# A change to a kernel

A Trainium2 kernel in raw Bass. Each change is traced through the code before it is run; then its result is given, and at the end why.

## The inputs

From the reference program:

~~~python
D_MODEL = 2048
BATCH = 1
SEQ = 256
DEPTH = 1
PE_DIM = 256
MIX_WIDTH = D_MODEL
ML_WIDTH = MIX_WIDTH // 2
ML_HEADS = 4
ML_DV = ML_WIDTH // ML_HEADS
ML_DQK = ML_DV // 2
ML_QK = ML_HEADS * ML_DQK
ML_CONV = 4
ML_CHUNK = 64
HG_WIDTH = MIX_WIDTH - ML_WIDTH
HG_EXPAND = 128
HG_HEADS = HG_WIDTH // HG_EXPAND
HG_DV = HG_WIDTH // HG_HEADS
HG_FDIM = HG_HEADS * HG_EXPAND
HG_CHUNK = 64
EPS = 1e-6
SPLIT_SIZES = (ML_QK, ML_QK, ML_WIDTH, ML_WIDTH, ML_WIDTH, ML_HEADS, ML_HEADS,
               HG_FDIM, HG_FDIM, HG_WIDTH, HG_WIDTH)
IN_COLS = sum(SPLIT_SIZES)
PLE_DIM = 256
CHUNK = 128
SGU_GROUPS = 8
SGU_GROUP_DIM = 128
SGU_WIDTH = SGU_GROUPS * SGU_GROUP_DIM
SB_HEADS = 8
SB_HEAD_DIM = 128
SB_WIDTH = SB_HEADS * SB_HEAD_DIM
Q_BLOCK = 128
FFN_HIDDEN = ((8 * D_MODEL + 3 * 256 - 1) // (3 * 256)) * 256
IN_COLS_2 = 2 * SGU_WIDTH + 3 * SB_WIDTH + 2 * D_MODEL
_drawn_inputs = setup_inputs
def setup_inputs(seed=0):
    out = dict(first_inputs(seed))
    for name, value in second_inputs(seed + 1).items():
        if name != "x":
            out[name + "_2"] = value
    return out
def setup_inputs(seed=0):
    import zlib
    import numpy as np
    out = dict(_drawn_inputs(seed))
    spreads = {}
    factors = {'conv_b': 8.0,
     'ml_b_i': 64.0,
     'ml_norm_w': 5.791,
     'hg_norm_w': 3.029,
     'pe_norm_w': 6.096,
     'sgu_norm_g_2': 5.029,
     'q_norm_g_2': 8.0,
     'k_norm_g_2': 8.0,
     'ple_norm_g_2': 25.233,
     'b_s_2': 2.701}
    for name, (base, spread) in spreads.items():
        noise = np.random.default_rng([zlib.crc32(name.encode()), seed]).standard_normal(out[name].shape)
        drawn = base * np.exp(spread * noise) if base else spread * noise
        out[name] = __import__('jax').numpy.asarray(drawn.astype(out[name].dtype))
    for name, factor in factors.items():
        out[name] = (out[name] * factor).astype(out[name].dtype)
    return out
~~~

## The kernel

This version passes the check below. Parts that the changes do not touch are left out, as marked.

~~~python
from contextlib import ExitStack
import concourse.bass as bass
from concourse import mybir
F32 = mybir.dt.float32
F32R = mybir.dt.float32r
I32 = mybir.dt.int32
ACT = mybir.ActivationFunctionType
ALU = mybir.AluOpType
AX = mybir.AxisListType
P = 128
D = 2048
KD = D // P
S = 256
T = S // P
COLS = 512
PK = 2
RAW = 8
RING = 4
EPS = 1e-6
ML_HEADS, ML_DQK, ML_DV, ML_TAPS = 4, 128, 256, 4
ML_W = ML_HEADS * ML_DV
HG_E = 128
SB_D = 128
PE_DIM = 256
FFN = 5632
MQ, MK, MV, MO, MZ, MI = 0, 512, 1024, 2048, 3072, 4096
HQ, HF, HI, HG = 4104, 5128, 6152, 7176
U2, S2, Q2, K2, V2, GA2, GB2 = 0, 1024, 2048, 3072, 4096, 5120, 7168
A_COLS = [HF, HQ, HI, HF + 512, HQ + 512, HI + 512, HG, MQ, MK, MV, MV + 512, HG + 512, MZ, MZ + 512, MO, MO + 512]
E1_COLS = [Q2, Q2 + 512, K2, K2 + 512, V2, V2 + 512, S2, S2 + 512, U2, U2 + 512]
HIDDEN = FFN // COLS
ROUND = 24
C_NORM, C_PE, C_ATTN, C_FFN, C_PLE, C_LB, C_CONVW = 0, 16, 32, 48, 64, 80, 96
C_CONVB, C_QN, C_KN, C_BS, C_MIX, C_FW, C_END = 128, 136, 137, 138, 146, 162, 178
LEVELS = [128 >> n for n in range(8)]
LAST_TILES = [(t, slice(h * S, (h + 1) * S)) for t in range(T) for h in range(2)]
A_TRANSPOSED = (0, 1, 3, 4, 7, 8)
A_GATED = (6, 11, 12, 13, 14, 15)
HG_START = (23, 49)
X_SQUARES = 11
ATT_START = (35, 55)
MERGE_FIRST = [("gA", 0), ("uA", 0)]
MERGE_LAST = [("uA", 3), ("uB", 3)]
MERGE_S = [1, 2, 3]
M_GROUPS = len(MERGE_S)
MERGED_AT = (2, 4, 6)
BLOCKS = [
# ... lines 48 to 71 stand in the diff
S_LEAD = 2
SUM_STEP = 5.2
SUMS_UPTO = {"hB0": 46, "hB1": 72, "hA": 101, "h1": 163, "f1": 198, "qk0": 205, "qk1": 213, "qk2": 221, "qk3": 229,
             "s0": 253, "s1": 261, "ffn": 275}
class Plan:
    def __init__(self):
        phases = [("A", [8] * 16), ("C", [8] * 4), ("DP", [1] * 4), ("D", [8] * 4), ("E1", [8] * 10)]
        self.slabs, self.first, self.g = [], {}, 0
        for name, counts in phases:
            self.first[name] = len(self.slabs)
            for n in counts:
                self.slabs.append(list(range(self.g, self.g + n)))
                self.g += n
        self.g_plan = self.g
        self.slot = {}
        self.loaded = {}
        self.loads = []
        self.last_use = {q: max(g for g in range(self.g_plan) if g % RAW == q) for q in range(RAW)}
        self.count = {("pair", q): len(range(q, self.g_plan // 2, RAW // 2)) - 1 for q in range(RAW // 2)}
        self.ffn = []
        self.s_at = {}
        self.after = {}
        self.block_end = []
        self.pending = {}
        self.ffn_slab = {}
        self.halves, self.g_block = 0, None
        self.half = {}
        self.plan_merge()
        self.plan_ffn()
        self.loads.sort(key=lambda x: (x[0], x[1]))
# ... lines 102 to 107 stand in the diff
    def plan_merge(self):
        self.first["E2"] = len(self.slabs)
        self.pair = 0
        for u in MERGE_FIRST:
            for x in self.unit(*u):
                self.add_std(x, 4)
        self.pair = 0
        for c in range(M_GROUPS):
            self.add_block(c)
        self.plan_s_loads(range(M_GROUPS))
        self.g_last = self.g
        self.pair = 0
        for u in MERGE_LAST:
            for x in self.unit(*u):
                self.add_std(x, 4)
        self.first["G"] = len(self.slabs)
        self.merge, self.ffn = self.ffn, []
        self.g_out = self.g
        for j in range(4):
            for x in self.unit("wo", j):
                self.add_std(x, 4)
        self.ffn = []
        for q in range(4):
            self.loads.append((self.g_last + 2 * q, self.g_out + 8 * q + 8, "resid", q, None))
        self.loads.append((self.g_out + 8, self.g_out + 24, "p", 0, None))
    def plan_ffn(self):
# ... lines 134 to 140 stand in the diff
        for c in range(M_GROUPS, S_GROUPS):
            self.add_block(c)
# ... lines 143 to 149 stand in the diff
        self.first["J"] = len(self.slabs)
        for q in range(4):
            for x in self.unit("gate2", 0, q):
                self.add_std(x, 4)
        self.tail = [x[1:] for x in self.ffn if x[1] >= self.g_tail]
        self.ffn = [x for x in self.ffn if x[1] < self.g_tail]
    def add_block(self, c):
        std = [x for u in BLOCKS[c][1] for x in self.unit(*u)]
        done = 0
# ... lines 159 to 165 stand in the diff
        assert done == 28
        self.block_end.append(self.g - 1)
    def add_std(self, x, pairs):
        role, j, q, p = x
        if p == 0:
            self.ffn_slab[role, j, q] = len(self.slabs)
            self.slabs.append([])
        n = self.ffn_slab[role, j, q]
        self.slabs[n].append(self.g)
        self.ffn.append(("std", self.g, n, role, j, q, p))
        if (p if role != "ple" else q) % 2 == 0:
            self.pending[role == "ple"] = (self.g, self.pair % pairs)
            self.pair += 1
        else:
            g0, pair = self.pending[role == "ple"]
            self.count["pair", pair] += 1
            free = max(self.last_use[2 * pair], self.last_use[2 * pair + 1])
            for i, g in enumerate((g0, self.g)):
                self.slot[g] = 2 * pair + i
                self.loaded[g] = (pair, 16 * self.count["pair", pair])
                self.last_use[2 * pair + i] = g
            self.loads.append((free, g0, "pair", pair, (role, j, q - 1, p) if role == "ple" else (role, j, q, p - 1)))
# ... lines 188 to 194 stand in the diff
        n = self.halves
        for c in groups:
            at = lambda i: self.s_at[(c, *S_ORDER[i])]
            for h in range(2):
                free = {0: self.g_plan + 9, M_GROUPS: self.g_block}.get(c)
                free = self.s_at[c - 1, "M4", 2 * h + 1] if free is None else free
                self.loads.append((free, self.s_at[c, "M1", 2 * h], "r1", h, c))
                self.loads.append((self.s_at[c, "M1", 2 * h + 1], self.s_at[c, "M5", 2 * h], "fifth", h, c))
            for i, (m, q) in enumerate(S_ORDER):
                for what, first, last in (("b21", "M2", "M2"), ("b22", "M6", "M3"), ("seventh", "M7", "M7")):
                    if m == first:
                        slot = RAW // 2 + n % 4
                        need = at(i - S_LEAD if m == "M6" else i)
                        self.loads.append((self.last_use[slot], need, "half", slot, (c, what, q)))
                        self.half[c, what, q] = (slot, 16 * (n // 4 + 1))
                        self.last_use[slot] = self.s_at[c, last, q]
                        n += 1
        self.halves = n
def plan_aux():
    names = []
    def two(name, *key):
        names.extend((name, *key, i) for i in range(2))
    two("tr", 0)
    two("tr", 1); two("diag", 0)
    names.extend(("level", 0, n) for n in range(6))
    two("tr", 3)
    names.extend(("level", 0, n) for n in range(6, 8))
    names.append(("flip", 0))
    two("tr", 4); two("pv", 0); two("diag", 1)
    names.extend(("level", 1, n) for n in range(8))
    two("tr", 7)
    names.append(("flip", 1))
    two("pv", 1); two("tr", 8)
    names.extend([("gates", 0), ("gatesT", 0), ("gtr", 0), ("atr", 0), ("bc", 0), ("bc", 1)])
    names.extend(("st", h) for h in range(4))
    names.extend(("mpv", h, t) for h in range(4) for t in range(2))
    names.extend(("yT", i) for i in (4, 5, 6, 7, 0, 1, 2, 3))
    names.extend(("hD", i) for i in range(8))
    names.extend(("hE", i) for i in range(8))
    two("tr2", 0); two("tr2", 1); two("tr2", 2)
    for b in range(2):
        names.extend(("z", b, h) for h in range(4))
        if b == 0:
            two("tr2", 3)
        names.extend(("tail", b, h) for h in range(4))
# ... lines 240 to 247 left out
def two_blocks_kernel(nc, A, out):
    PLAN = Plan()
    SLABS, FIRST, S_AT = PLAN.slabs, PLAN.first, PLAN.s_at
    AUX = plan_aux()
    ctx = ExitStack()
    with ctx:
# ... lines 254 to 308 left out
        gate = [sb(f"gate{i}", [P, T, COLS]) for i in range(2)]
# ... lines 310 to 359 left out
        ple = sb("ple", [P, T, D], at=rd)
# ... lines 361 to 388 left out
        SUM_AT = [int(24 + SUM_STEP * i) for i in range(int(116 // SUM_STEP) + 1)] + [144 + 8 * i for i in range(7)]
        SUM_AT += [199 + int(5.4 * i) for i in (0, 1, 2, 3, 8, 9, 10, 11, 12, 13)]
        SUM_AT += [PLAN.g_plan + 1 + 4 * i for i in range(4)]
        SUM_AT += [PLAN.g_out + 11 + 6 * i for i in range(4 * S_GROUPS - len(SUM_AT))]
# ... lines 393 to 412 left out
        def slab_made(eng, n, i=0):
            eng.wait_ge(piece_used, SLABS[n][-1] + 1 + i * ROUND)
        def slab_taken(eng, n, i=0):
            eng.wait_ge(acc_free[n % 2], n // 2 + 1 + i)
        out_k = lambda role, j, p: (4 * j + p * PK) if role == "out1" else 4 * j[p // 2] + p % 2 * PK
# ... lines 418 to 451 left out
        def s_columns(c, half):
            j = BLOCKS[c][0] * COLS
            return ("w_in_2", (GA2, GB2)[half] + j) if c < M_GROUPS else ("w_ffn_in_2", (FFN, 0)[half] + j)
        def s_done(eng, c, m):
            eng.wait_ge(piece_used, S_AT[c, m, 3] + 1)
        def std_at(role, j, q, p):
            return SLABS[PLAN.ffn_slab[role, j, q]][p]
        def slab_end(role, j, q=0):
            return SLABS[PLAN.ffn_slab[role, j, q]][-1]
        FILL_AT = [PLAN.after[c, t] for c, t, *_ in FILLS]
        def fills_before(g, bank):
            return max([0] + [f + 1 for f, at in enumerate(FILL_AT) if at < g and FILLS[f][4] == bank])
        S_J = [None] * M_GROUPS + [j for j, _ in BLOCKS[M_GROUPS:]]
        STD_J = [j for j in range(HIDDEN) if j not in S_J]
        hid_of = lambda c: MERGE_A[MERGE_S[c]] if c < M_GROUPS else (*hid_s, hid_std)[HID_S[c - M_GROUPS]]
        MERGE_A = {0: gate[0], 1: merge_h[0], 2: gate[0], 3: merge_h[1]}
        MERGE_B = {0: merge_gate, 1: gate[1], 2: merge_gate, 3: gate[1]}
        second_of = lambda c: MERGE_B[MERGE_S[c]] if c < M_GROUPS else gate[1]
        MERGE_TO = {0: merged, 1: merge_h[0], 2: gate[0], 3: merge_h[1]}
# ... lines 471 to 478 left out
        def filled(eng, j, h):
            eng.wait_ge(sem("tr_taken"), 1 + [x[2:4] for x in FILLS].index((j, h)))
        def fill_place(f):
            c, _, _, _, b = FILLS[f]
# ... lines 483 to 485 left out
        def fill_dst(x, f):
            _, _, j, h, _ = FILLS[f]
            return hidT[HID_T[j]][x][:, 2 * h:2 * h + 2, :]
        def tail_end(q):
            return SLABS[PLAN.ffn_slab["out1", OUT_LAST, q]][-1]
        def pieces(n, count):
            return [(g, s, p) for s in range(n, n + count) for p, g in enumerate(SLABS[s])]
# ... lines 493 to 496 left out
        POWS = [("x", T), ("hB0", 8), ("hB1", 8), ("hA", 8), ("h1", T), ("f1", T), ("f2", T), ("qk0", 8), ("qk1", 8),
                ("qk2", 8), ("qk3", 8), ("s0", 8), ("s1", 8), ("ffn", T), ("ple", T)]
# ... lines 499 to 505 left out
        def _(sp):
            piece = [0]
            copied = [0]
            def copies_for_sums(g):
                while copied[0] < len(SUM_AT) and SUM_AT[copied[0]] <= g:
# ... lines 511 to 573 left out
            def load_ffn(free, to, pair, what):
                role, j, q, p = what
                if role == "ple":
                    src = two_short("w_ple_2", q)
                else:
                    if role in ("out", "out1"):
                        w, c, k = "w_ffn_out_2", q * COLS, out_k(role, j, p)
                    else:
                        w, c, k = {"gate": ("w_ffn_in_2", j * COLS, p * PK), "up": ("w_ffn_in_2", FFN + j * COLS, p * PK),
# ... lines 583 to 589 left out
            def load_r1(free, h, c):
# ... lines 591 to 594 left out
                if c == M_GROUPS:
# ... lines 596 to 608 left out
            for free, need, kind, to, what in PLAN.loads:
# ... lines 610 to 618 left out
                if kind == "resid":
                    sp.wait_ge(lo_ready, free + 1)
                    sp.wait_ge(piece_used, S_AT[M_GROUPS - 1, "M3", 3] + 1)
# ... lines 622 to 640 left out
        def _(pool):
# ... lines 642 to 660 left out
            link(pool.affine_select(out=strict[:, :], in_=ones[:, 0:P], compare_op=ALU.is_gt, fill=0.0, base=0,
                                    pattern=[[1, P]], channel_multiplier=-1))
            link(pool.affine_select(out=later[:, :], in_=ones[:, 0:P], compare_op=ALU.is_gt, fill=0.0, base=0,
                                    pattern=[[-1, P]], channel_multiplier=1))
            link(pool.affine_select(out=sel[:, :, :], in_=sel[:, :, :], compare_op=ALU.not_equal, fill=1.0, base=0,
                                    pattern=[[-1, 4], [0, P]], channel_multiplier=1))
            link(pool.affine_select(out=flip[:, :], in_=flip[:, :], compare_op=ALU.not_equal, fill=1.0, base=-(P - 1),
                                    pattern=[[1, P]], channel_multiplier=1))
            for n, s in enumerate(LEVELS[1:]):
                for t, (first, sign) in enumerate(((0, 1), (P - 1, -1))):
                    m = lmask[:, n, t, :].rearrange("p (n s) -> p n s", s=s)
                    link(pool.affine_select(out=m, in_=m, compare_op=ALU.is_ge, fill=0.0, base=first,
                                            pattern=[[-2 * s, 64 // s], [0, s]], channel_multiplier=sign))
            settle()
            for n, s in enumerate(LEVELS[1:]):
                for t, (first, sign) in enumerate(((0, 1), (P - 1, -1))):
                    m = lmask[:, n, t, :].rearrange("p (n s) -> p n s", s=s)
                    link(pool.affine_select(out=m, in_=m, compare_op=ALU.is_ge, fill=0.0, base=s - 1 - first,
                                            pattern=[[2 * s, 64 // s], [0, s]], channel_multiplier=-sign))
            link(pool.memset(minus_half[:, :], -0.5))
            settle()
            pool.sem_inc(sem("consts_ready"), 1)
            added = [0]
            def add_in_dram(upto):
                while added[0] < upto:
                    i = added[0]
                    added[0] += 1
                    pool.wait_ge(piece_used, SUM_AT[i])
                    pool.wait_ge(sem(f"copied{i % 4}"), 16 * (i // 4 + 1))
                    pool.dma_start(summed[i], sum_terms(i)[1], accum_op=ALU.add, max_dma_last_dim=8192)\
                        .then_inc(sem(f"summed{i % 4}"), 16)
            for i, (name, n) in enumerate(POWS):
                add_in_dram(len([g for g in SUM_AT if g <= SUMS_UPTO.get(name, 0)]))
                if name == "qk0":
                    pool.wait_ge(sem("ws_loaded"), 16)
                    pool.affine_select(out=wsT[:, :, :], in_=wsT[:, :, :], compare_op=ALU.is_ge, fill=0.0, base=0,
                                       pattern=[[0, 8], [1, P]], channel_multiplier=-1).then_inc(sem("ws_masked"), 1)
                if name in ("ffn", "ple"):
                    for c in range(M_GROUPS) if name == "ffn" else range(M_GROUPS, S_GROUPS):
                        add_in_dram(len([g for g in SUM_AT if g < S_AT[c, "M6", 0]]))
                        for m, (what, before) in S_DMA.items():
                            for q in range(4):
                                pool.wait_ge(lo_ready, S_AT[c, before, q] + 1)
                                pool.dma_start(r1[:, q], s_weights(c, what, q), accum_op=ALU.add).then_inc(sem(f"r1_added{q}"), 16)
                if name == "ffn":
                    add_in_dram(len(SUM_AT))
                pool.wait_ge(pow_in, i + 1)
                pool.tensor_tensor(rstd[:, i, 0:n], var[:, i, 0:n], minus_half[:, 0:n], ALU.pow).then_inc(pow_out, 1)
        @block.scalar
        def _(act):
            steps = [0]
            gates = [0]
            def link(ins):
                steps[0] += 1
                ins.then_inc(sem("act_step"), 1)
                act.wait_ge(sem("act_step"), steps[0])
            def split_hi(g, i=0):
                if g < RAW:
                    act.wait_ge(first_loaded[g], 16)
                elif g < PLAN.g_plan:
                    act.wait_ge(raw_loaded[g // 2 % (RAW // 2)], 16 * (g // RAW) + i * (16 * ROUND // RAW))
                else:
                    pair, count = PLAN.loaded[g]
                    act.wait_ge(raw_loaded[pair], count)
                if g >= RING:
                    act.wait_ge(piece_used, g - RING + 1 + i * ROUND)
                act.activation(whi[:, g % RING], raw_piece(g), ACT.Copy).then_inc(hi_ready, 1)
            def act_split(u, dst, c0, gain=None, n=2):
                aux_filled(act, u)
                for c in range(n):
                    ins = act.activation(dst[0][:, c0 + c, :], bank(u)[:, c * S:(c + 1) * S], ACT.Copy,
                                         scale=1.0 if gain is None else gain[:, c0 + c:c0 + c + 1])
                ins.then_inc(split_hi_done, 1)
            def x_hi(i):
                act.wait_ge(sem(f"x_first{i}"), 16)
                for k in range(2 * i, 2 * i + 2):
                    ins = act.activation(actA[0][:, k, :], x_T[:, k, :], ACT.Copy, scale=x_gain[:, k:k + 1])
                ins.then_inc(sem("x_hi"), 1)
            def four_hi(dst):
                act.activation(dst, aux[:, :, 0:S], ACT.Copy).then_inc(split_hi_done, 1)
            def squares(src, dst):
                link(act.activation(junk[:, 0:src.shape[-1]], src, ACT.Square, accum_out=dst))
            def gated(n, func, r, buf=None, i=0):
                slab_made(act, n, i)
                powered(act, r) if r in SLOT else act.wait_ge(sem("r_e_ready"), 1)
                buf = gate[gates[0] % 2] if buf is None else buf
                gates[0] += 1
                for t in range(T):
                    scale = r_tok(r, t) if r in SLOT else r_e[:, t:t + 1]
                    ins = act.activation(buf[:, t, :], acc2(n)[:, t, :], func, scale=scale)
                ins.then_inc(gate_ready, 1)
            def gelu(n, dst):
# ... lines 753 to 765 left out
            for s in range(16):
                for p in range(8):
# ... lines 768 to 775 left out
                    else:
                        split_hi(SLABS[FIRST["A"] + s][p])
# ... lines 778 to 851 left out
            for s in range(4):
                for p in range(8):
                    split_hi(SLABS[FIRST["C"] + s][p])
# ... lines 855 to 864 left out
            for q in range(4):
                split_hi(SLABS[FIRST["DP"] + q][0])
            for s in range(4):
                for p in range(8):
                    split_hi(SLABS[FIRST["D"] + s][p])
# ... lines 870 to 883 left out
            for s in range(10):
                for p in range(8):
                    n = FIRST["E1"] + s
                    split_hi(SLABS[n][p])
# ... lines 888 to 900 left out
                    if 1 <= s <= 4 and p == 4:
                        act.wait_ge(sem("qk_tok"), s)
                        for t in range(T):
                            for h in range(4):
                                squares(gate[(s - 1) % 2][:, t, h * P:(h + 1) * P],
# ... lines 906 to 942 left out
            def s_copies(g, c):
                if g == S_AT[c, "M2", 3]:
                    s_done(act, c, "M1")
                    if 0 < c < M_GROUPS and MERGE_S[c] == 2:
                        u_used(act, "uA", 0)
                    act.activation(hid_of(c)[:, 0, :], s_bank(c, "M1"), ACT.Copy).then_inc(sem("s_first"), 1)
                if g == S_AT[c, "M5", 3] + 3:
                    s_done(act, c, "M5")
                    if 0 < c < M_GROUPS:
# ... lines 952 to 959 left out
            for kind, g, *x in PLAN.merge:
                if kind == "std":
# ... lines 962 to 982 left out
                for c in range(M_GROUPS):
# ... lines 984 to 998 left out
            for s in range(4):
                for p in range(8):
                    split_hi(SLABS[FIRST["G"] + s][p])
# ... lines 1002 to 1008 left out
            def s_silu(c):
                act.wait_ge(sem("s_gate_in"), c + 1)
                act.wait_ge(sem("s_first_row"), c + 1)
                for u in range(T):
                    ins = act.activation(gate[1][:, u, :], gate[1][:, u, :], ACT.Silu, scale=r_tok("ffn", u))
# ... lines 1014 to 1017 left out
            for kind, g, *x in PLAN.ffn:
                if kind == "std":
# ... lines 1020 to 1022 left out
                t = g - PLAN.g_ffn
# ... lines 1024 to 1033 left out
                for i, j in enumerate(STD_J):
                    if g == slab_end("gate", j) + 4:
                        act.wait_ge(sem("hid_ready"), i)
                        gated(PLAN.ffn_slab["gate", j, 0], ACT.Silu, "ffn", gate[0])
# ... lines 1038 to 1040 left out
                for c in range(M_GROUPS, S_GROUPS):
# ... lines 1042 to 1044 left out
            for t, (g, n, role, _, q, p) in enumerate(PLAN.tail):
# ... lines 1046 to 1051 left out
                for x in range(4):
                    if g == tail_end(x) + 4:
                        resid_squares(x, "ple", "h_added", 9 + x)
# ... lines 1055 to 1057 left out
                if role == "gate2" and q > 0 and p == 3:
                    if q > 1:
                        act.wait_ge(sem("out_ready"), q - 1)
                    gated(n - 1, ACT.Sigmoid, "ple", gate[(q - 1) % 2])
            act.wait_ge(sem("out_ready"), 2)
            for i, (t, cols) in enumerate(LAST_TILES):
                act.wait_ge(sem("last_tile"), t + 1)
                act.activation(gate[1][:, t, cols], acc2(FIRST["J"] + 3)[:, t, cols], ACT.Sigmoid, scale=r_tok("ple", t))\
                    .then_inc(sem("last_gate"), 1)
        @block.tensor
        def _(pe):
# ... lines 1069 to 1088 left out
            def piece(n, p, act, k, last, i=0, slabs=0):
                g = SLABS[n][p]
# ... lines 1091 to 1104 left out
            def last_piece(n, p, act, k):
                g = SLABS[n][p]
# ... lines 1107 to 1135 left out
            def tr_slab(s):
                n = FIRST["A"] + s
                slab_taken(pe, n)
                for i in range(2):
                    transposes(("tr", s, i), gate[s % 2], 2 * i)
# ... lines 1141 to 1310 left out
            def tr2_slab(s):
                pe.wait_ge(sem("qk_normed"), s + 1)
                for i in range(2):
                    transposes(("tr2", s, i), gate[s % 2], 2 * i)
# ... lines 1315 to 1322 left out
            def att_tail(b):
                pe.wait_ge(sem("att_l"), b + 1)
                for j in range(4):
                    u = AUX[("tail", b, j)]
# ... lines 1327 to 1383 left out
            def s_piece(g, c, m, q):
                if m == "M1" and q == 0:
# ... lines 1386 to 1390 left out
                    if c == M_GROUPS:
                        for i in range(4, 8):
                            aux_taken(pe, AUX[("hH", i)])
                    if c > M_GROUPS:
# ... lines 1395 to 1398 left out
                if m == "M7" and q == 0:
                    pe.wait_ge(sem("merge_forms_lo" if c < M_GROUPS else "forms_lo"), 4)
# ... lines 1401 to 1407 left out
                if m == "M7" and q == 0 and c >= M_GROUPS:
# ... lines 1409 to 1411 left out
                whole, parts = (actB, merge_form_T) if c < M_GROUPS else (actA, formT)
# ... lines 1413 to 1427 left out
            def merged_chunks(s):
                if s == 0:
                    pe.wait_ge(sem("hid_odd_ready"), M_GROUPS)
# ... lines 1431 to 1465 left out
                        merged_chunks(3)
                    if s > 0 and p == 1:
                        pe.wait_ge(sem("h_added"), 4 + s)
                        for i in range(2):
                            transposes(("hH", 2 * s - 2 + i), resid, 4 * s - 4 + 2 * i)
            def fill(f):
                c, _, j, h, b = FILLS[f]
                if j in S_J:
                    pe.wait_ge(sem("hid_odd_ready"), S_J.index(j) + 1)
                    src = hid_of(S_J.index(j))
                else:
                    pe.wait_ge(sem("hid_ready"), STD_J.index(j) + 1)
                    src = hid_std
                if f == 0:
                    for i in range(4, 8):
                        aux_taken(pe, AUX[("hH", i)])
                else:
                    same = [x for x in range(f) if fill_place(x) == fill_place(f)]
                    if same:
                        pe.wait_ge(sem("tr_taken"), same[-1] + 1)
                if b == "e":
                    pe.wait_ge(sem("s_up"), c + 1)
                elif b == "a":
                    pe.wait_ge(sem("hid_odd_ready"), c)
                else:
                    pe.wait_ge(sem("s_second_row"), c)
                for i in range(2):
                    for t in range(T):
                        ins = pe.transpose(fill_bank(f)[:, i, t * P:(t + 1) * P], src[:, t, (2 * h + i) * P:(2 * h + i + 1) * P],
                                           ident[:, :])
                ins.then_inc(sem("tr_full"), 1)
            def out_piece(n, role, j, q, p):
                if role == "out1":
                    if q == 0:
                        filled(pe, j, p)
                    piece(n, p, hidT[HID_T[j]], p * PK, p == 1)
                else:
                    if q == 0:
                        filled(pe, j[p // 2], p % 2)
                    piece(n, p, hidT[HID_T[j[p // 2]]], p % 2 * PK, p == 3)
            for kind, g, *x in PLAN.ffn:
                if kind == "s":
# ... lines 1508 to 1514 stand in the diff
                            aux_taken(pe, AUX[("hH", p)])
                        piece(n, p, actA, p * PK, p == 7)
                if g == PLAN.g_ffn + 1:
                    pe.wait_ge(sem("h_added"), 8)
                    for i in range(6, 8):
                        transposes(("hH", i), resid, 2 * i)
                for f, at in enumerate(FILL_AT):
                    if g == at:
                        fill(f)
            for t, (g, n, role, j, q, p) in enumerate(PLAN.tail):
                if role == "ple":
                    pe.wait_ge(sem("p_back"), 32)
                    piece(n, 0, pT[1], 0, True)
                elif role in ("out", "out1"):
                    out_piece(n, role, j, q, p)
                else:
                    if q == 0:
                        aux_taken(pe, AUX[("hJ", p)])
                    if (q, p) == (3, 7):
                        last_piece(n, p, actB, p * PK)
                    else:
                        piece(n, p, actB, p * PK, p == 7)
                for f, at in enumerate(FILL_AT):
                    if g == at:
                        fill(f)
                for x in range(4):
                    if g == tail_end(x) + 2:
                        pe.wait_ge(sem("h_added"), 9 + x)
                        for i in range(2):
                            transposes(("hJ", 2 * x + i), resid, 4 * x + 2 * i)
        @block.vector
        def _(dve):
            steps = [0]
            gates = [0]
            def link(ins):
                steps[0] += 1
                ins.then_inc(sem("dve_step"), 1)
                dve.wait_ge(sem("dve_step"), steps[0])
            def split_lo(g, i=0):
                dve.wait_ge(hi_ready, g + 1 + i * ROUND)
                dve.tensor_tensor(wlo[:, g % RING], raw_piece(g), whi[:, g % RING].bitcast(F32), ALU.subtract)\
                    .then_inc(lo_ready, 1)
# ... lines 1557 to 1593 left out
            def next_gate(i=0):
                gates[0] += 1
                dve.wait_ge(gate_ready, gates[0] + i)
                return gate[(gates[0] - 1) % 2]
# ... lines 1598 to 1808 left out
            def a_evacuate(s):
# ... lines 1810 to 1813 left out
                if s in A_TRANSPOSED:
                    scaled(n, gate[s % 2], r).then_inc(acc_free[n % 2], 1)
# ... lines 1816 to 1829 left out
            for s in range(16):
                for p in range(8):
# ... lines 1832 to 1834 left out
                    split_lo(SLABS[FIRST["A"] + s][p])
# ... lines 1836 to 1921 left out
            for s in range(4):
                for p in range(8):
                    split_lo(SLABS[FIRST["C"] + s][p])
# ... lines 1925 to 1934 left out
            def d_gate(s):
# ... lines 1936 to 1938 left out
                link(dve.tensor_tensor(g[:, :, :], g[:, :, :], ple[:, :, s * COLS:(s + 1) * COLS], ALU.mult))
# ... lines 1940 to 1950 left out
            for t, (g, n, p) in enumerate(pieces(FIRST["DP"], 8)):
# ... lines 1952 to 1955 left out
                if 3 <= t < 7:
                    ple_slab(FIRST["DP"] + t - 3, t - 3, ple)
# ... lines 1958 to 1976 left out
            def qk_scale(s):
                powered(dve, f"qk{s}")
                x = gate[s % 2][:, :, :].rearrange("p t (h c) -> p t h c", h=4)
# ... lines 1980 to 2007 left out
            def att_arg(b):
                for j in range(4):
                    u = AUX[("tail", b, j)]
                    aux_filled(dve, u)
                    dve.tensor_tensor(zt[:, j, :], zt[:, j, :], bank(u, 384), ALU.subtract).then_inc(aux_free[u % 4], 1)
                for j in range(4):
                    aux_taken(dve, AUX[("tail", b, j)])
# ... lines 2015 to 2063 left out
            for s in range(10):
                n = FIRST["E1"] + s
                for p in range(8):
                    split_lo(SLABS[n][p])
# ... lines 2068 to 2093 left out
                    if 1 <= s <= 4:
                        if p == 3:
                            scaled(n - 1, gate[(s - 1) % 2], rE).then_inc(acc_free[(n - 1) % 2], 1)
# ... lines 2097 to 2179 left out
            for kind, g, *x in PLAN.merge:
                if kind == "std":
# ... lines 2182 to 2205 left out
                for j in range(4):
                    for role in ("uA", "uB"):
                        if g == slab_end(role, j) + (2 if slab_end(role, j) in PLAN.block_end else 3):
                            u_product(role, j)
                for c in range(M_GROUPS):
# ... lines 2211 to 2219 left out
            for s in range(4):
                n = FIRST["G"] + s
                for p in range(8):
                    split_lo(SLABS[n][p])
# ... lines 2224 to 2232 left out
            def hidden(n):
                slab_made(dve, n)
                for t in range(T):
                    ins = dve.scalar_tensor_tensor(out=hid_std[:, t, :], in0=acc2(n)[:, t, :], scalar=r_tok("ffn", t),
                                                   in1=gate[0][:, t, :], op0=ALU.mult, op1=ALU.mult)
# ... lines 2238 to 2240 left out
            def fill_lo(f):
                dve.wait_ge(sem("tr_hi"), f + 1)
                dve.tensor_tensor(fill_dst(1, f), fill_bank(f), fill_dst(0, f).bitcast(F32), ALU.subtract).then_inc(sem("tr_taken"), 1)
            def act_whole(half):
                if half == 0:
                    dve.wait_ge(piece_used, PLAN.g_ffn)
                    aux_taken(dve, AUX[("hH", 7)])
                for k in range(8 * half, 8 * half + 8, 4):
                    ins = dve.tensor_tensor(hT[:, k:k + 4, :], actA[0][:, k:k + 4, :].bitcast(F32), actA[1][:, k:k + 4, :].bitcast(F32),
                                            ALU.add)
                link(ins)
            def act_form(f):
                a11, a12 = hT[:, 0:8, 0:P], hT[:, 8:16, 0:P]
                a21, a22 = hT[:, 0:8, P:S], hT[:, 8:16, P:S]
                x, y, op = {0: (a21, a22, ALU.subtract), 2: (a11, a21, ALU.subtract), 1: (forms[:, 0], a11, ALU.subtract),
                            3: (a12, forms[:, 1], ALU.add)}[f]
                link(dve.tensor_tensor(forms[:, f], x, y, op))
                if f == 3:
                    dve.sem_inc(sem("forms_summed"), 1)
            def act_form_lo(f):
                dve.wait_ge(sem("forms_hi"), 1)
                dve.tensor_tensor(formT[1][:, f], forms[:, f], formT[0][:, f].bitcast(F32), ALU.subtract).then_inc(sem("forms_lo"), 1)
                if f == 3:
                    dve.wait_ge(sem("forms_lo"), 4)
            def s_hidden(c):
                s_done(dve, c, "M4")
                dve.wait_ge(sem("s_up"), c + 1)
                h = hid_of(c)
                link(dve.tensor_tensor(h[:, 1, :], h[:, 1, :], s_bank(c, "M4"), ALU.add))
                dve.wait_ge(sem("s_gate"), c + 1)
                for t in range(T):
                    ins = dve.scalar_tensor_tensor(out=h[:, t, :], in0=h[:, t, :], scalar=r_tok("ffn", t), in1=gate[1][:, t, :],
                                                   op0=ALU.mult, op1=ALU.mult)
                ins.then_inc(sem("hid_odd_ready"), 1)
            def out_added(n, q):
                slab_made(dve, n)
                x = resid[:, :, q * COLS:(q + 1) * COLS]
                dve.tensor_tensor(x, x, acc2(n), ALU.add).then_inc(acc_free[n % 2], 1)
            def between(g):
                for i, j in enumerate(STD_J):
                    if g == slab_end("gate", j) + 4:
                        gate_taken(PLAN.ffn_slab["gate", j, 0])
# ... lines 2283 to 2289 stand in the diff
                        fill_lo(f)
                for c in range(M_GROUPS, S_GROUPS):
                    if g == S_AT[c, "M2", 3] + 3:
                        s_up(c)
                    if g == S_AT[c, "M3", 3] + 3:
                        s_gates(c)
                    if g == S_AT[c, "M4", 3] + 3:
                        s_hidden(c)
            for kind, g, *x in PLAN.ffn:
                if kind == "std":
                    split_lo(g)
                else:
                    c, i, m, q = x
                    s_lo(g, c, m, q)
                    if i + S_LEAD < 28 and S_ORDER[i + S_LEAD] in S_SUMS:
                        s_sum(c, *S_ORDER[i + S_LEAD])
                t = g - PLAN.g_ffn
                if t == 3:
                    add_slab(FIRST["F0"] - 1, 3)
                if t == 5:
                    for i in range(6, 8):
                        lo_split(AUX[("hH", i)], actA, 2 * i, gains[:, C_FFN:C_FFN + KD])
                if t == 6:
                    dve.wait_ge(sem("ss_ffn"), 4)
                    row_variance("ffn")
                if t in (7, 8):
                    act_whole(t - 7)
                if 9 <= t < 13:
                    act_form((0, 2, 1, 3)[t - 9])
                if 14 <= t < 18:
                    act_form_lo(t - 14)
                between(g)
            def j_gate(s):
                n = FIRST["J"] + s
                g = gate[s % 2]
                gate_taken(n)
                link(dve.tensor_tensor(g[:, :, :], g[:, :, :], ple2[:, :, s * COLS:(s + 1) * COLS], ALU.mult))
                x = resid[:, :, s * COLS:(s + 1) * COLS]
                dve.tensor_tensor(x, x, g[:, :, :], ALU.add).then_inc(sem("out_ready"), 1)
            for t, (g, n, role, _, q, p) in enumerate(PLAN.tail):
# ... lines 2330 to 2336 stand in the diff
                for x in range(4):
                    if g == tail_end(x) + 6:
                        for i in range(2):
                            lo_split(AUX[("hJ", 2 * x + i)], actB, 4 * x + 2 * i, gains[:, C_PLE:C_PLE + KD])
                if t == len(PLAN.tail) - 26:
                    dve.wait_ge(sem("ss_ple"), 4)
                    row_variance("ple")
                if role == "gate2" and q > 0 and p == 3:
                    j_gate(q - 1)
            for i, (t, cols) in enumerate(LAST_TILES):
                dve.wait_ge(sem("last_gate"), i + 1)
                g, x = gate[1][:, t, cols], resid[:, t, 3 * COLS:4 * COLS][:, cols]
                link(dve.tensor_tensor(g, g, ple2[:, t, 3 * COLS:4 * COLS][:, cols], ALU.mult))
                dve.tensor_tensor(x, x, g, ALU.add).then_inc(sem("out_ready"), 1)
_VECTORS = ["norm_w", "pe_norm_w", "attn_norm_g_2", "ffn_norm_g_2", "ple_norm_g_2", "hg_lb", "conv_w", "conv_b", "q_norm_g_2",
            "k_norm_g_2", "b_s_2", "ml_norm_w", "hg_norm_w", "final_norm_w"]
_WEIGHTS = ["w_out", "w_pg", "w_in_2", "w_up_a_2", "w_up_b_2", "w_o_2", "w_ffn_in_2", "w_ffn_out_2", "w_ple_gate_2"]
_AS_THEY_ARE = ["ml_b_i", "ml_b_f", "final_norm_w", "sgu_norm_g_2"]
def _lay_out(inputs, np):
    def woven(w):
        k, n = w.shape
        return w.reshape(k, n // COLS, COLS // 2, 2).swapaxes(2, 3).reshape(k, n)
    def blocks(w):
        k, n = w.shape
        return woven(w).reshape(k // 512, 4, P, n // COLS, COLS).transpose(3, 0, 2, 1, 4)
    def short(w):
        return woven(w).reshape(PK, P, w.shape[1] // COLS, COLS).transpose(1, 2, 0, 3)
    laid = {name: inputs[name] for name in _AS_THEY_ARE}
    x = inputs["x"][0]
    laid["x"] = x.reshape(T, P, D).transpose(1, 0, 2)
    columns = x.T.reshape(KD, P, S).transpose(1, 0, 2).reshape(P, KD * S)
    laid["x_gain_and_columns"] = np.concatenate([inputs["norm_w"].reshape(KD, P).T, columns], axis=1)
    for name in _WEIGHTS:
        laid[name] = blocks(inputs[name][0])
    w = inputs["w_in"][0]
    laid["w_in"] = blocks(np.concatenate([w[:, :MI], w[:, HQ:]], axis=1))
    laid["w_in_gates"] = w[:, MI:HQ].reshape(KD, P, HQ - MI).transpose(1, 0, 2)
    for name in ("w_pe", "w_ple_2"):
        laid[name] = short(inputs[name][0])
    for name in ("p", "p_2"):
        laid[name] = inputs[name][0, 0].T.reshape(PK, P, S).transpose(1, 0, 2)
    laid["w_s_2"] = inputs["w_s_2"][0].transpose(2, 0, 1)
    laid["vectors"] = np.concatenate([inputs[name].reshape(-1, P) for name in _VECTORS], axis=0).T
# ... lines 2380 to 2393 left out
~~~

## The check

Each version is built for the chip and then run in the instruction-level simulator with its race detector on. The run must end, and the outputs must be finite and agree with the reference within bounds. A version can fail by a data race, a semaphore race, a deadlock, NaN or inf, wrong values, a read of memory that it has not written, or a refusal by the build. The simulator fills memory that was never written with NaN and refuses most reads of bytes that still belong to an earlier tile.

## Change 1, to the kernel above

~~~diff
--- before.py
+++ after.py
@@ -48,24 +48,30 @@
     (1, [("gB", 0), ("uB", 0, 0, 0, 2)]),
     (2, [("uB", 0, 0, 2, 4), ("uA", 1), ("uB", 1)]),
     (3, [("uA", 2), ("uB", 2)]),
-    (1, [("gate", 3), ("up", 3, 0, 0, 2)]),
-    (2, [("up", 3, 0, 2, 8), ("out", (0, 1), 0, 0, 4)]),
-    (4, [("out", (0, 1), 0, 4, 8), ("out", (0, 1), 2, 0, 6)]),
-    (5, [("out", (0, 1), 2, 6, 8), ("out", (3, 2), 0)]),
-    (6, [("out", (3, 2), 2), ("out", (4, 5), 0, 0, 2)]),
-    (7, [("out", (4, 5), 0, 2, 8), ("out", (4, 5), 2, 0, 4)]),
-    (8, [("out", (4, 5), 2, 4, 8), ("out", (6, 7), 0, 0, 6)]),
-    (9, [("out", (6, 7), 0, 6, 8), ("out", (6, 7), 2)]),
-    (10, [("out", (8, 9), 0), ("out", (8, 9), 2)]),
+    (1, [("up", 0, 0, 4, 8), ("out1", 0, 0), ("out1", 0, 1)]),
+    (2, [("out1", 0, 2), ("out1", 0, 3)]),
+    (3, [("out", (1, 2), 0)]),
+    (4, [("out", (1, 2), 2)]),
+    (5, [("out", (3, 4), 0)]),
+    (6, [("out", (3, 4), 2)]),
+    (7, [("out", (5, 6), 0)]),
+    (8, [("out", (5, 6), 2)]),
+    (9, [("out", (7, 8), 0)]),
+    (10, [("out", (7, 8), 2), ("out1", 9, 0), ("out1", 9, 1)]),
 ]
-FILLS = [(0, 1, 0, 0, "d"), (0, 2, 0, 1, "d"), (1, 1, 1, 0, "d"), (1, 2, 1, 1, "d"), (2, 7, 3, 0, "e"), (2, 9, 3, 1, "e"),
-         (3, 1, 2, 0, "d"), (3, 2, 2, 1, "d"), (4, 2, 4, 0, "d"), (4, 6, 4, 1, "e"), (4, 8, 5, 0, "e"), (5, 0, 5, 1, "d"),
-         (5, 9, 6, 0, "e"), (6, 1, 6, 1, "d"), (6, 2, 7, 0, "d"), (6, 6, 7, 1, "e"), (7, 6, 8, 0, "e"), (7, 8, 8, 1, "e"),
-         (8, 1, 9, 0, "d"), (8, 1, 9, 1, "a"), (9, 1, 10, 0, "d"), (9, 2, 10, 1, "a")]
+S_UPTO = {M_GROUPS: (0, 4, 8, 18, 21, 24, 28, 28), M_GROUPS + 1: (3, 10, 18, 28)}
+FILLS = [(0, ("s", 12), 0, 0, "e"), (0, ("s", 16), 0, 1, "e"), (1, 3, 1, 0, "e"), (1, ("s", 22), 1, 1, "e"),
+         (2, 3, 2, 0, "e"), (2, ("s", 14), 2, 1, "e"), (3, 4, 3, 0, "e"), (3, 6, 3, 1, "e"),
+         (4, 1, 4, 0, "d"), (4, 3, 4, 1, "e"), (5, 4, 5, 0, "e"), (5, 6, 5, 1, "e"),
+         (6, 1, 6, 0, "d"), (6, 3, 6, 1, "e"), (7, 4, 7, 0, "e"), (7, 6, 7, 1, "e"),
+         (8, 1, 8, 0, "d"), (8, 3, 8, 1, "e"), (9, 4, 9, 0, "e"), (9, 6, 9, 1, "e"),
+         (10, 1, 10, 0, "d"), (10, 2, 10, 1, "a")]
 FILLS = [(c + M_GROUPS, *x) for c, *x in FILLS]
-HID_T = {0: 0, 1: 1, 2: 1, 3: 0, 4: 0, 5: 1, 6: 0, 7: 1, 8: 0, 9: 1, 10: 2}
-HID_S = [0, 1, 0, 2, 1, 0, 2, 1, 0]
+HID_T = {j: j % 2 for j in range(10)}
+HID_T[10] = 2
+HID_S = [0, 1] * 5
 OUT_LAST = 10
+LAST_OUT = [(9, 2), (9, 3)] + [(OUT_LAST, q) for q in range(4)]
 S_GROUPS = len(BLOCKS)
 S_ORDER = [(m, q) for m in ("M1", "M2", "M7", "M5") for q in range(4)] \
     + [("M6", 0), ("M6", 1), ("M3", 0), ("M6", 2), ("M3", 1), ("M6", 3), ("M3", 2), ("M3", 3)] + [("M4", q) for q in range(4)]
@@ -102,6 +108,8 @@
         for free, need, *_ in self.loads:
             assert free < need
     def unit(self, role, j, q=0, start=0, stop=8):
+        if role == "out1":
+            return [(role, j, q, p) for p in range(2)]
         if role == "out":
             return [(role, j, q + i, p) for h in range(2) for i in range(2) for p in (2 * h, 2 * h + 1)][start:stop]
         return [(role, j, q, p) for p in range(4 if role in ("uA", "uB") else 8)][start:stop]
@@ -134,7 +142,7 @@
         self.g_ffn = self.g
         self.first["F0"] = len(self.slabs)
         self.pair = self.g // 2
-        for x in self.unit("gate", 0) + self.unit("up", 0):
+        for x in self.unit("gate", 0) + self.unit("up", 0, 0, 0, 4):
             self.add_std(x, 4)
         self.g_block = self.g_ffn + 10
         self.pair = 0
@@ -143,7 +151,7 @@
         self.plan_s_loads(range(M_GROUPS, S_GROUPS))
         self.g_tail = self.g
         self.pair = 0
-        tail = [("ple", 0, q, 0) for q in range(4)] + [("out1", OUT_LAST, q, p) for q in range(4) for p in range(2)]
+        tail = [("ple", 0, q, 0) for q in range(4)] + [x for j, q in LAST_OUT for x in self.unit("out1", j, q)]
         for x in tail:
             self.add_std(x, 4)
         self.after.update({(S_GROUPS, t): self.g_tail + t for t in range(len(tail))})
@@ -159,7 +167,7 @@
         for t, x in enumerate(std):
             self.after[c, t] = self.g
             self.add_std(x, 2)
-            upto = max(0, min(28, t * 28 // (len(std) - (1 if c == M_GROUPS - 1 else 3))))
+            upto = S_UPTO[c][t] if c in S_UPTO else min(28, t * 28 // (len(std) - (1 if c == M_GROUPS - 1 else 3)))
             while done < upto:
                 self.add_s(c, done)
                 done += 1
@@ -188,7 +196,7 @@
         self.g += 1
     def add_s(self, c, i):
         m, q = S_ORDER[i]
-        self.s_at[c, m, q] = self.g
+        self.s_at[c, m, q] = self.after[c, ("s", i)] = self.g
         self.ffn.append(("s", self.g, c, i, m, q))
         self.g += 1
     def plan_s_loads(self, groups):
@@ -1508,7 +1516,7 @@
                     s_piece(g, x[0], x[2], x[3])
                 else:
                     n, role, j, q, p = x
-                    if role == "out":
+                    if role in ("out", "out1"):
                         out_piece(n, role, j, q, p)
                     else:
                         if j == 0 and role == "gate":
@@ -2283,7 +2291,7 @@
                     if g == slab_end("up", j) + (2 if slab_end("up", j) in PLAN.block_end else 3):
                         hidden(PLAN.ffn_slab["up", j, 0])
                 for (role, j, q), n in PLAN.ffn_slab.items():
-                    if role == "out" and g == SLABS[n][-1] + (2 if SLABS[n][-1] in PLAN.block_end else 3):
+                    if (role == "out" or role == "out1" and j != OUT_LAST) and g == SLABS[n][-1] + (2 if SLABS[n][-1] in PLAN.block_end else 3):
                         out_added(n, q)
                 for f, at in enumerate(FILL_AT):
                     if g == at + 3:
@@ -2330,7 +2338,7 @@
                 split_lo(g)
                 between(g)
                 for (r, j, x), m in PLAN.ffn_slab.items():
-                    if r == "out1" and g == SLABS[m][-1] + 2:
+                    if r == "out1" and j == OUT_LAST and g == SLABS[m][-1] + 2:
                         add_slab(m, x)
                     if r == "ple" and g == SLABS[m][-1] + 1:
                         ple_slab(m, x, ple2)
~~~

### Trace

1. The diff, in order.
 - `BLOCKS`: nine FFN blocks become ten, with hidden tiles 1 to 10. The "out"/"out1" work is redistributed, and "gate",3 and "up",3 are gone.
 - `S_UPTO`: new pacing for c=3 and c=4. `FILLS` is rewritten, some keys now being `("s", i)`.
 - `HID_T` and `HID_S` become alternating maps (hidT and hid_s buffers). `LAST_OUT` adds (9,2),(9,3) to the tail.
 - `unit` gains "out1". The FFN prologue shrinks from 16 pieces to 12. The tail list comes from `LAST_OUT`.
 - `add_block` takes `S_UPTO`; `add_s` also records `after[c, ("s", i)]`.
 - PE sends "out1" to `out_piece`. DVE `between` handles "out1" with j != 10 by `out_added`; the tail keeps `add_slab` for j == 10 only.
 - Indirectly, `S_GROUPS = len(BLOCKS)` goes from 12 to 13.

2. Do the block counts hold at build time? `BLOCKS[3]` gives up pieces 4..7 (4) plus two out1 units (4), so 8 pieces, and `S_UPTO[3]` has 8 entries ending in 28. `BLOCKS[4]` has 2+2=4 pieces, and `S_UPTO[4]` has 4 entries ending in 28. A middle block c=5 has 8 pieces: t*28//5 reaches 28 at t=5. The last, c=12, has 8+4=12 pieces: t*28//9 reaches 28 at t=9. `assert done == 28` holds.

3. Do the FILLS keys exist? After the shift they run from (3,("s",12)) to (13,1),(13,2). The former is set by `add_s`. With S_GROUPS=13, the latter come from `self.after.update({(S_GROUPS, t): ...})`, with 4+12=16 tail entries. `HID_S` has ten entries for c-3 = 0..9, so no lookup fails.

4. `assert free < need`, first trips. Prologue pieces are g_ffn+0..11. Block c=3 goes: std +12, std +13, s +14..+17, std +18, s +19..+22. The first block pair (+12,+13) has free at most +11. The next pair 0 load is free at +13 and needed later. r1 for c=3: free = g_block = g_ffn+10, need = M1 q0 = +14. The b21 half for M2 q0 is needed at +19, with free at most +11. Within a block, M6 q0 needs at(14) and its slot was last used by M7 q0, index 8. For c=4, r1 is free at M4 of c=3, which precedes M1 of c=4. No printed assertion fires.

5. Does `out_added` cover out1 pieces of tile 0 and tile 9? (0,q) and (9,0),(9,1) meet `role == "out1" and j != OUT_LAST` in `between`. (9,2),(9,3) lie in the tail, whose DVE loop also calls `between(g)`. Tile 10 goes to `add_slab`. Each slab is added once by exactly one path.

6. What else depends on `S_GROUPS`? The weight sums in DRAM: `SUM_AT += [PLAN.g_out + 11 + 6 * i for i in range(4 * S_GROUPS - len(SUM_AT))]`. Length before that line: int(116//5.2)+1 = 23, plus 7, plus 10, plus 4, which is 44. Formerly 4*12-44 = 4 entries: g_out+11, 17, 23, 29. Now 4*13-44 = 8 entries: g_out+11, 17, 23, 29, 35, 41, 47, 53. Phase G has four units "wo" of 8 pieces, so g_ffn = g_out+32. The four new entries are g_ffn+3, +9, +15, +21.

7. Who waits on those? In the Pool stream, `add_in_dram` does `pool.wait_ge(piece_used, SUM_AT[i])`. For name "ffn" the code runs `add_in_dram(len(SUM_AT))`, and only afterwards `pool.wait_ge(pow_in, i + 1)` and the `ALU.pow` with `.then_inc(pow_out, 1)`. So the rstd of "ffn" is produced only once piece_used reaches g_ffn+21. Formerly the last wait was g_out+29 = g_ffn-3, met before the FFN began.

8. Can PE reach g_ffn+21 without that rstd? STD_J is now [0], because S_J holds 1..10. `slab_end("gate", 0)` is g_ffn+7. ScalarE at g == g_ffn+11 runs `gated(..., ACT.Silu, "ffn", gate[0])`, whose `powered(act, r)` waits for the "ffn" pow. The body of `powered` is left out, but its use guards `r_tok(r, t)`, which is the result of that `pow_out` increment.

9. The cycle with numbers. ScalarE blocks at +11, at best after splitting piece +11. Pieces +12 and +13 are std (up 0, p=4 and 5), so their whi comes from `split_hi` later in the same ScalarE stream. DVE's `split_lo` waits `hi_ready`, and PE needs both halves. Thus piece_used cannot pass g_ffn+12. Pool passes the entries +3 and +9 and then sits on piece_used >= g_ffn+15. Pool waits for PE, PE for ScalarE's hi, ScalarE for Pool's pow_out.

10. Could an earlier Pool call absorb the waits? `add_in_dram` keeps one in-order counter, and any earlier call for +15 would block on the same count before pow "ffn". Does SP offer a way round? The `copied` semaphores are an extra condition and relax nothing. DVE at t == 6 only supplies `pow_in`, which Pool has not reached.

11. Remaining places, briefly. hidT reuse by alternating parity depends on out pieces preceding later fills; its waits are partly left out, so no claim is made. Such a hazard would arise with fills at or after s index 12 of c=3, beyond g_ffn+12, and is never reached.

12. Weighing: build-time assertions close in steps 2 to 4. The wait cycle of step 9 holds on every schedule, and comes before any new fill or out1 piece executes. The forecast is a deadlock at the start of the FFN phase, caused by four more DRAM sums placed ahead of the "ffn" pow on Pool.

Verdict before the run: it deadlocks (chance of passing: 4 in 100).

### Result

The version deadlocked.

~~~text
DeadlockException: Deadlock detected!
simulate(): machine quiescent with 42 timeline(s) still parked — deadlock:
  core 0 I-11720: parked on SemWait { wait: SyncWait { sync_type: semaphore, id: 113, ant_name: Some("hi_ready"), wait_mode: sem_ge_imm, wait_value: Some(453), wait_reg: None }, receive_overhead_ns: 29 }
  core 0 I-117
~~~

## Trying a fix

Step 9 found this fault. In the cut message, I-11720 waits `hi_ready` 453; `g_ffn` is 440, so that is piece 452, its +12. Pool's matching wait is `piece_used` 455. A repair must finish all eight late sums without pieces beyond +11; respacing them keeps Pool's order.

~~~diff
--- before.py
+++ after.py
@@ -398,5 +398,5 @@
         SUM_AT += [199 + int(5.4 * i) for i in (0, 1, 2, 3, 8, 9, 10, 11, 12, 13)]
         SUM_AT += [PLAN.g_plan + 1 + 4 * i for i in range(4)]
-        SUM_AT += [PLAN.g_out + 11 + 6 * i for i in range(4 * S_GROUPS - len(SUM_AT))]
+        SUM_AT += [PLAN.g_out + 8 + 3 * i for i in range(4 * S_GROUPS - len(SUM_AT))]
         acc = ctx.enter_context(nc.psum_tensor("acc", [P, 4, COLS], F32))
         aux = ctx.enter_context(nc.psum_tensor("aux", [P, 4, COLS], F32))
~~~

The eight entries become 416 to 437, so the last is again `g_out` + 29, three pieces before `g_ffn`, and Pool reaches the "ffn" pow without new pieces. The closer spacing could expose a reuse problem in the four `copied` or `summed` semaphores, whose SP side is left out. The new fills and `hidT` reuse also run for the first time. Their printed waits look consistent, so passing is more likely than not. Chance of passing: 71 in 100.

The patched version deadlocked.

~~~text
DeadlockException: Deadlock detected!
simulate(): machine quiescent with 32 timeline(s) still parked — deadlock:
  core 0 I-11097: parked on DeviceAcquire { device: Engine { engine: PE, component: WAIT_STAGE }, role: OTHER, parts: DeviceParts { mask: 65535, mode: 0 } }
  core 0 I-11097: parked on SemWait { wait: SyncWait { sync_type: semaphore, id: 113, ant_name: Some("hi_ready"), wait_mode: sem_ge_imm, wait_value: Some(413), wait_reg: None }, receive_overhead_ns: 29 }
  core 0 I-11098: parked on DeviceAcquire { device: Engine { engine: PE, component: WAIT_STAGE }, role: OTHER, parts: DeviceParts { mask: 65535, mode: 0 } }
  core 0 I-11099: parked on DeviceAcquire { device: Engine { engine: PE, component: WAIT_STAGE }, role: OTHER, parts: DeviceParts { mask: 65535, mode: 0 } }
[cut]
~~~

### A second try, on top of the first

The first fault's message no longer shows, but the run stops earlier: the first patch brought in this second deadlock. In the cut message a waiter needs `hi_ready` 413, so piece 412, `g_out` + 4, has no high half. Its load is free at 405. The loads sort earlier a "resid" load free at 404 with need 432. Likely SP issues copies up to a load's need, each after the sum four before it. Entries 416 to 431 then include the fifth late copy, whose predecessor sum needs `piece_used` 416, while SP still owes piece 412. A repair must keep only four sums late and complete the additional four before the "resid" loads. Continuing the 277, 281, 285, 289 series to 305 supplies that, and the old late spacing returns.

~~~diff
--- before.py
+++ after.py
@@ -397,6 +397,6 @@
         SUM_AT = [int(24 + SUM_STEP * i) for i in range(int(116 // SUM_STEP) + 1)] + [144 + 8 * i for i in range(7)]
         SUM_AT += [199 + int(5.4 * i) for i in (0, 1, 2, 3, 8, 9, 10, 11, 12, 13)]
-        SUM_AT += [PLAN.g_plan + 1 + 4 * i for i in range(4)]
-        SUM_AT += [PLAN.g_out + 8 + 3 * i for i in range(4 * S_GROUPS - len(SUM_AT))]
+        SUM_AT += [PLAN.g_plan + 1 + 4 * i for i in range(8)]
+        SUM_AT += [PLAN.g_out + 11 + 6 * i for i in range(4 * S_GROUPS - len(SUM_AT))]
         acc = ctx.enter_context(nc.psum_tensor("acc", [P, 4, COLS], F32))
         aux = ctx.enter_context(nc.psum_tensor("aux", [P, 4, COLS], F32))
~~~

The late entries are again 419, 425, 431 and 437, all before `g_ffn` 440, and their predecessors end at 305. The four additional ones, 293 to 305, precede M6 of block 0 at 310 and do not pass M5 at 305, so Pool's `r1` additions should not be held too long. The SP model rests on left-out lines, and the new fills and `hidT` reuse have not yet run, so a hidden second fault remains possible. Chance of passing: 77 in 100.

The patched version passed the check.

The run confirms that the respaced sums remove both deadlocks; it was simulated, with no chip run. The patch cures, giving up the late place of four sums. "A repair must finish all eight late sums" and "must keep only four sums late" are false: sums may follow the "ffn" pow, so `add_in_dram(len(SUM_AT))` is another place where a mend could be tried. The SP order guessed from left-out lines fits both runs but is not proven.

## Why change 1 failed

The deciding rule comes from the code: a queue's instruction behind a semaphore wait cannot supply what the wait depends on. Before the change the last sum wait lay ahead of `g_ffn`, which protected the "ffn" pow. The second deadlock likely follows the same rule on SP: a load queued behind a copy cannot feed the pieces that the copy waits for. The debugging page of the Trainium skill lists unsatisfiable semaphore waits as a cause of hangs, so a chip would hang too.

The trace in hindsight. The forecast was right. Steps 6 to 9 decided it, and they hold. Step 8 rested on the left-out body of `powered`; the stall at exactly piece 452 bears out that reading. The patched version answers the doubt of step 11 as far as the simulator goes: the alternating `HID_T` fills pass there. They were not run on a chip.

To carry over. When a change raises a count such as `S_GROUPS`, recompute every schedule list derived from it, and check that no engine waits on a later piece before it issues a result that piece depends on. Repeat the check for each queue when a repair moves the entries.
